# A change to a kernel

A Trainium2 kernel in raw Bass. Each change is traced through the code before it is run; then its result is given, and at the end why.

## The inputs

From the reference program:

~~~python
D_MODEL = 4096
BATCH = 1
SEQ = 256
DEPTH = 1
D_MIX = D_MODEL
MLSTM_WIDTH = D_MIX // 2
MLSTM_HEADS = 4
MLSTM_V_DIM = MLSTM_WIDTH // MLSTM_HEADS
MLSTM_QK_DIM = MLSTM_V_DIM // 2
MLSTM_QK_WIDTH = MLSTM_HEADS * MLSTM_QK_DIM
MLSTM_CHUNK = 64
CONV_WIDTH = 4
NSA_WIDTH = D_MIX - MLSTM_WIDTH
NSA_HEAD_DIM = 128
NSA_HEADS = NSA_WIDTH // NSA_HEAD_DIM
NSA_KV_GROUPS = 4
NSA_HPG = NSA_HEADS // NSA_KV_GROUPS
NSA_KV_WIDTH = NSA_KV_GROUPS * NSA_HEAD_DIM
CMP_BLOCK = 32
CMP_STRIDE = 16
SLC_BLOCK = 64
SLC_TOP_N = 16
WINDOW = 512
QUERY_BLOCK = 64
FORCE_BONUS = 1000.0
REL_BUCKETS = 32
REL_MAX_EXACT = REL_BUCKETS // 2
REL_MAX_DISTANCE = 1024
RMS_EPS = 1e-6
NEG_LOGIT = -1e30
SPLIT_SIZES = (
    MLSTM_QK_WIDTH, MLSTM_QK_WIDTH, MLSTM_WIDTH, MLSTM_WIDTH, MLSTM_WIDTH,
    MLSTM_HEADS, MLSTM_HEADS,
    NSA_WIDTH,
    NSA_KV_WIDTH, NSA_KV_WIDTH,
    NSA_KV_WIDTH, NSA_KV_WIDTH,
    NSA_KV_WIDTH, NSA_KV_WIDTH,
    3 * NSA_HEADS,
    NSA_WIDTH,
)
def setup_inputs(seed: int = 0) -> dict:
    key = jax.random.key(seed)
    ks = jax.random.split(key, 16)
    nrm = jax.random.normal
    f32 = jnp.float32
    return {
        "x": nrm(ks[0], (BATCH, SEQ, D_MODEL), f32),
        "norm_gain": 1.0 + 0.02 * nrm(ks[1], (D_MODEL,), f32),
        "w_in": nrm(ks[2], (D_MODEL, IN_COLS), f32) * D_MODEL ** -0.5,
        "w_conv": nrm(ks[3], (CONV_WIDTH, 2 * MLSTM_QK_WIDTH), f32) * CONV_WIDTH ** -0.5,
        "b_igate": 0.1 * nrm(ks[4], (MLSTM_HEADS,), f32),
        "b_fgate": 3.0 + 0.5 * nrm(ks[5], (MLSTM_HEADS,), f32),
        "mlstm_norm_gain": 1.0 + 0.02 * nrm(ks[6], (MLSTM_WIDTH,), f32),
        "cmp_k_pos": 0.1 * nrm(ks[7], (CMP_BLOCK, NSA_HEAD_DIM), f32),
        "cmp_k_w1": nrm(ks[8], (CMP_BLOCK, NSA_HEAD_DIM, NSA_HEAD_DIM), f32) * (CMP_BLOCK * NSA_HEAD_DIM) ** -0.5,
        "cmp_k_w2": nrm(ks[9], (NSA_HEAD_DIM, NSA_HEAD_DIM), f32) * NSA_HEAD_DIM ** -0.5,
        "cmp_v_pos": 0.1 * nrm(ks[10], (CMP_BLOCK, NSA_HEAD_DIM), f32),
        "cmp_v_w1": nrm(ks[11], (CMP_BLOCK, NSA_HEAD_DIM, NSA_HEAD_DIM), f32) * (CMP_BLOCK * NSA_HEAD_DIM) ** -0.5,
        "cmp_v_w2": nrm(ks[12], (NSA_HEAD_DIM, NSA_HEAD_DIM), f32) * NSA_HEAD_DIM ** -0.5,
        "rel_bias": 0.5 * nrm(ks[13], (REL_BUCKETS, NSA_HEADS), f32),
        "w_out": nrm(ks[14], (D_MIX, D_MODEL), f32) * D_MIX ** -0.5,
        "final_norm_gain": 1.0 + 0.02 * nrm(ks[15], (D_MODEL,), f32),
    }
def setup_inputs(seed=0):
    import zlib
    import numpy as np
    out = dict(_drawn_inputs(seed))
    spreads = {}
    factors = {'norm_gain': 3.787,
     'b_igate': 8.0,
     'mlstm_norm_gain': 7.184,
     'cmp_k_pos': 8.0,
     'cmp_k_w1': 2.716,
     'cmp_k_w2': 2.771,
     'cmp_v_pos': 5.289,
     'final_norm_gain': 2.826}
    for name, (base, spread) in spreads.items():
        noise = np.random.default_rng([zlib.crc32(name.encode()), seed]).standard_normal(out[name].shape)
        drawn = base * np.exp(spread * noise) if base else spread * noise
        out[name] = jnp.asarray(drawn.astype(out[name].dtype))
    for name, factor in factors.items():
        out[name] = (out[name] * factor).astype(out[name].dtype)
    return out
~~~

## The kernel

This version passes the check below. Parts that the changes do not touch are left out, as marked.

~~~python
import math
from contextlib import ExitStack
import numpy as np
import concourse.bass as bass
from concourse import mybir
F32 = mybir.dt.float32
F32R = mybir.dt.float32r
ALU = mybir.AluOpType
ACT = mybir.ActivationFunctionType
AX = mybir.AxisListType.X
P = 128
T = 256
TT = T // P
D = 4096
KT_IN = D // P
BW = 512
PAIRS = KT_IN // 2
RING = 4
# ... lines 19 to 21 left out
GROUPS, HPG, DH = 4, 4, 128
HEADS_A = GROUPS * HPG
N_CMP, CMP_L, CMP_S = 15, 32, 16
BUCKETS = 32
# ... lines 26 to 33 left out
N_IF, N_GATE = 2 * HEADS_M, 3 * HEADS_A
N_SMALL = N_IF + N_GATE
B_KV, B_Q0, B_NSA, B_MLSTM, B_OUT = 0, 6, 7, 15, 30
N_OUT = D // BW
SMALL_PAIRS, CMP_PAIRS = 4, 4
EXTRA = SMALL_PAIRS + 2 * CMP_PAIRS
SMALL_K = KT_IN // SMALL_PAIRS
# ... lines 41 to 51 stand in the diff
NP16 = 16
CPAD = T + NP16
MIX_EARLY, MIX_LATE = PAIRS - 2, 11
# ... lines 55 to 67 left out
def hybrid_layer(nc, x, norm_gain, w_in, w_conv, b_igate, b_fgate, mlstm_norm_gain,
# ... lines 69 to 71 left out
    with ctx:
        def sb(name, cols, dt=F32, parts=P):
            return ctx.enter_context(nc.sbuf_tensor(name, [parts, cols], dt))
        def sem(name):
            return ctx.enter_context(nc.semaphore(name))
        def bank(name):
            return ctx.enter_context(nc.psum_tensor(name, [P, 512], F32))
# ... lines 79 to 86 stand in the diff
        def at(name, kib, cols, dt=F32, parts=P):
            return nc.alloc_sbuf_tensor_at(name, [parts, cols], dt,
                                           offset=arena_start + int(kib * KIB))
        wide = at("wide", 0, TT * D)
        x_nat = wide[:, :].rearrange("p (a d) -> p a d", a=TT)
        mix_a = wide[:, 0:D].rearrange("p (a c) -> p a c", a=TT)
        mix_m = wide[:, D:2 * D].rearrange("p (a c) -> p a c", a=TT)
        res = x_nat
        cin = []
# ... lines 96 to 98 left out
        k_hi, k_lo = [at(n, 16 + 8 * i, 2 * GROUPS * T, F32R)[:, :].rearrange(
            "p (j g t) -> p j g t", j=2, g=GROUPS) for i, n in enumerate(("k_hi", "k_lo"))]
        Z = 32
        stage = at("stage", Z, TT * BW)[:, :].rearrange("p (a c) -> p a c", a=TT)
# ... lines 103 to 118 stand in the diff
        conv_in = at("conv_in", Z + 16, 4 * PADT)[:, :].rearrange("p (c t) -> p c t", t=PADT)
        qk = at("qk", Z + 20.25, 4 * T)[:, :].rearrange("p (c t) -> p c t", t=T)
        qk_sig = flat(ebuf).rearrange("p (c t) -> p c t", t=T)
        qk_hi, qk_lo = [at(n, Z + 24.25 + 4 * i, 4 * T, F32R)[:, :].rearrange(
# ... lines 123 to 128 left out
        wexp = at("wexp", Z + 48.25, 384)
        sw = at("sw", Z + 49.75, 384)
        sw_hi, sw_lo = [at(n, Z + 51.25 + 1.5 * i, 384, F32R) for i, n in enumerate(("sw_hi", "sw_lo"))]
        gain_f = at("gain_f", Z + 16, D)
# ... lines 133 to 138 stand in the diff
        gain_rows = at("gain_rows", Z + 32, P, parts=KT_IN)
        pos_rows = at("pos_rows", Z + 32.5, 2 * P, parts=CMP_L)
        gain_m_rows = at("gain_m_rows", Z + 33.5, P, parts=KT_IN // 2)
        junk = at("junk", Z + 36, 1024)
# ... lines 143 to 149 left out
        diag_mask = c128[:, 2 * P:3 * P]
        o = 3 * P
# ... lines 152 to 157 stand in the diff
        gain_mix = sb("gain_mix", KT_IN)
        pos_t = sb("pos_t", 2 * CMP_L)
        conv_w = sb("conv_w", 16 * 4)
        w2 = sb("w2", 2 * P)
# ... lines 162 to 164 left out
        rstd = sb("rstd", TT)
# ... lines 166 to 168 left out
        def by_head(name, n=HEADS_M):
            return sb(name, TT * n)[:, :].rearrange("p (a n) -> p a n", a=TT)
        small = by_head("small", N_SMALL)
        g_sig = by_head("g_sig", N_GATE)
        f_abs, log_f, f_cum = by_head("f_abs"), by_head("log_f"), by_head("f_cum")
# ... lines 174 to 180 stand in the diff
        rsum = sb("rsum", 3)
        coef = sb("coef", 3)
        den = sb("den", TT)
        ssm = sb("ssm", TT)
# ... lines 185 to 188 left out
        acc = [[bank("acc_a0"), bank("acc_a1")], [bank("acc_b0"), bank("acc_b1")]]
        bx, by, bz, bv = bank("bank_x"), bank("bank_y"), bank("bank_z"), bank("bank_v")
# ... lines 191 to 195 left out
        consts_in = sem("consts_in")
        w_loaded = [sem(f"w_loaded{i}") for i in range(RING)]
        hi_done = sem("hi_done")
        lo_done = sem("lo_done")
        pe_used = sem("pe_used")
        acc0_full = sem("acc0_full")
        acc0_free = sem("acc0_free")
        acc1_free = sem("acc1_free")
# ... lines 204 to 206 left out
        pre_pe, pre_dve, pre_act, pre_pool = [sem(f"pre_{e}") for e in ("pe", "dve", "act", "pool")]
# ... lines 208 to 214 left out
        tr_lo = sem("tr_lo")
        v_split_hi = sem("v_split_hi")
        v_split_lo = sem("v_split_lo")
        s_ready = sem("s_ready")
# ... lines 219 to 224 left out
        o_ready = sem("o_ready")
        o_done = sem("o_done")
        az_e = sem("az_e")
        az_r = sem("az_r")
        az_mul = sem("az_mul")
# ... lines 230 to 235 stand in the diff
        conv_r = sem("conv_r")
        qk_done = sem("qk_done")
# ... lines 238 to 267 left out
        N_CONST = 11
        XC = 512
        T_CK, T_CV, T_SK, T_WK, T_AQ, T_MQK = 0, 1, 2, 3, 4, 8
# ... lines 271 to 276 left out
        def _(sp):
            extra = 0
            def fetch(q, s, parts):
                if not isinstance(q, int) or q >= RING:
                    sp.wait_ge(lo_done, q - RING + 1)
# ... lines 282 to 314 left out
            def extra_pair(q, i):
                s = q % RING
                if i < SMALL_PAIRS:
                    dst = slot_of(s)[:, 0:SMALL_K * N_SMALL].rearrange(
# ... lines 319 to 334 left out
            extra = EXTRA
# ... lines 336 to 356 left out
            for i in range(4):
                cols = slice(i * 1024, (i + 1) * 1024)
                sp.wait_ge(y0_done, i + 1)
                sp.dma_start(y_dram[:, 0, cols], res[:, 0, cols]).then_inc(stored, 16)
                sp.wait_ge(y1_done, i + 1)
                sp.dma_start(y_dram[:, 1, cols], res[:, 1, cols]).then_inc(stored, 16)
            sp.wait_ge(stored, 8 * 16)
        @block.tensor
        def _(pe):
            extra = 0
            def passes(dst, a, b, start, stop):
# ... lines 368 to 386 stand in the diff
            def stream(b, parity, pieces=None):
                free = None
                if not isinstance(b, int) or b >= 2:
                    free = ((acc0_free, b - 1), (acc1_free, b - 1))
# ... lines 391 to 394 left out
            def transpose_stage(event, b):
                pe.wait_ge(acc0_free, b + 1)
                pe.wait_ge(acc1_free, b + 1)
                if not isinstance(event, int) or event > 0:
                    pe.wait_ge(tr_lo, event)
                for cc in range(4):
                    for t in range(TT):
                        o = (cc % 2) * T + t * P
                        last = pe.transpose((bv, bx)[cc // 2][:, o:o + P],
                                            stage[:, t, cc * P:(cc + 1) * P], ident)
                last.then_inc(tr_done, 1)
# ... lines 406 to 415 left out
            def prepare_rows():
                pe.wait_ge(consts_in, 16 * N_CONST)
# ... lines 418 to 422 left out
                for c in range(16):
                    last = pe.transpose(bx[:, 128 + 4 * c:132 + 4 * c],
                                        conv_rows[:, c * P:(c + 1) * P], ident[0:4, 0:4])
                last.then_inc(pre_pe, 1)
# ... lines 427 to 436 stand in the diff
                         ).then_inc(pre_pe, 1)
            x_t(0)
# ... lines 439 to 448 left out
                    prepare_bias(c - 7)
            pe.wait_ge(pre_dve, 2)
# ... lines 451 to 489 stand in the diff
                pe.wait_ge(tr_lo, T_SK + 1)
                pe.matmul(by[:, 0:GROUPS * NP16], w2[:, 0:P], hid[:, 0:GROUPS * NP16],
# ... lines 492 to 497 left out
            def running_sum():
                pe.wait_ge(pre_dve, 8)
# ... lines 500 to 503 left out
            def a_rows():
                pe.wait_ge(pre_dve, 9)
# ... lines 506 to 509 left out
            def m_columns():
                pe.wait_ge(pre_dve, 10)
# ... lines 512 to 515 left out
            def key_block():
                pe.wait_ge(pre_dve, 5)
                transpose_stage(T_SK, 2)
            def window_key_block():
                pe.wait_ge(pre_dve, 11)
# ... lines 521 to 526 left out
            def group_pieces(g):
                def logits(u):
                    hh, t = divmod(u, TT)
                    n = P * (t + 1)
                    q = [m[:, hh, t * P:(t + 1) * P] for m in (q_hi, q_lo)]
                    if u == 0:
                        pe.wait_ge(tr_lo, g + (T_AQ + 1))
                    else:
                        pe.wait_ge(l_done, g * UNITS + u)
# ... lines 536 to 544 stand in the diff
                    pe.wait_ge(p_done, g * UNITS + u + 1)
                    for b in range(2):
                        for s in range(t + 1):
                            pe.transpose(bz[:, (2 * b + s) * P:(2 * b + s + 1) * P],
# ... lines 549 to 555 stand in the diff
                    pe.wait_ge(pt_lo_done, g * UNITS + u + 1)
# ... lines 557 to 568 stand in the diff
                    entries += [(s + 3, lambda u=u: weights_t(u)), (s + 4, lambda u=u: values(u))]
                entries += [(UNIT0 + UNIT_STEP * u, lambda u=u: logits(u)) for u in range(UNITS)]
                return piece_map(*entries)
# ... lines 572 to 585 left out
            def head_pieces(h):
# ... lines 587 to 596 left out
                def numerator():
                    pe.wait_ge(sw_lo_done, h + 1)
                    pe.wait_ge(v_split_lo, h + 3)
                    parts = ((0, 0, 0), (1, 0, 1), (1, 1, 2))
                    for t, s, i in parts:
                        cols = slice(i * P, (i + 1) * P)
# ... lines 603 to 618 left out
            def mix_t(c):
                if c == 0:
                    pe.wait_ge(hm_done, HEADS_M)
                if c < PAIRS // 2:
                    src, col = mix_a, c * 2 * P
                    pe.wait_ge(az_free, GROUPS + 1)
                else:
                    src, col = mix_m, (c - PAIRS // 2) * 2 * P
# ... lines 627 to 651 left out
        def _(act):
            chain = Count()
            extra = 0
            def link(ins):
                chain.n += 1
                ins.then_inc(act_chain, 1)
                act.wait_ge(act_chain, chain.value())
            def split(q, s, turn):
# ... lines 660 to 662 left out
                cols = slice(s * 2 * BW, (s + 1) * 2 * BW)
# ... lines 664 to 682 left out
            def transposed(event, dst):
                act.wait_ge(tr_done, event + 1)
                act.activation(dst(0), tiles(bv[:, :]), ACT.Copy)
                act.activation(dst(1), tiles(bx[:, :]), ACT.Copy).then_inc(tr_hi, 1)
            def staged_values(b, dst):
                act.wait_ge(acc1_free, b + 1)
                act.wait_ge(acc0_free, b + 1)
                act.activation(dst, stage[:, :, :], ACT.Copy).then_inc(v_split_hi, 1)
# ... lines 691 to 702 left out
            def x_hi(c, gain=gain_t, banks=acc[1]):
                act.wait_ge(ht_ready, c + 1)
                if c >= PAIRS:
                    act.wait_ge(pe_used, (B_OUT - 1) * PAIRS + (EXTRA + 1) + c - PAIRS)
                for k in range(2):
                    kk = (2 * c + k) % KT_IN
# ... lines 709 to 713 left out
            act.activation(spare[:, 0:1], gain_t[:, 0:1], ACT.Copy).then_inc(pre_act, 1)
# ... lines 715 to 717 left out
            for dst, src in loads:
                act.dma_start(dst, src).then_inc(consts_in, 16)
            split(1, 1, LOADED)
            split(2, 2, LOADED)
            for c in range(PAIRS):
# ... lines 723 to 728 stand in the diff
                                   ACT.Copy)
                    act.activation(pos_t[:, :], bx[:, 0:2 * CMP_L], ACT.Copy)
                    act.activation(conv_w[:, :], bx[:, 128:192], ACT.Copy).then_inc(pre_act, 1)
                if c == 12:
                    act.wait_ge(pre_dve, 1)
                    act.dma_start(toe_dram.ap(), toe_row[:, :].unsqueeze(1).broadcast_to(
                        [HEADS_A, P, TOE])).then_inc(toe_out, 16)
# ... lines 736 to 741 left out
            act.activation(spare[:, 1:2], gain_t[:, 0:1], ACT.Copy).then_inc(pre_act, 1)
# ... lines 743 to 758 left out
            def exponentials_1():
                act.wait_ge(pre_dve, 5)
                act.activation(hid_e[:, :], hid[:, :], ACT.Exp, scale=-1.0).then_inc(pre_act, 1)
                act.wait_ge(pre_dve, 6)
                act.activation(g_sig[:, :, :], small[:, :, N_IF:], ACT.Exp, scale=-1.0
                               ).then_inc(pre_act, 1)
                link(act.activation(log_f[:, :, :], f_abs[:, :, :], ACT.Exp, scale=-1.0))
                act.activation(log_f[:, :, :], log_f[:, :, :], ACT.Ln, bias=1.0
                               ).then_inc(pre_act, 1)
            def compressed_hi():
                act.wait_ge(pre_pe, 6)
                act.activation(kc_hi[:, :], by[:, 0:GROUPS * NP16], ACT.Copy)
                act.activation(vc_hi[0:N_CMP, :], bz[0:N_CMP, :], ACT.Copy).then_inc(pre_act, 1)
            def e_neg_m_exp():
                act.wait_ge(pre_dve, 11)
                act.activation(e_neg_m[:, :, :], e_neg_m[:, :, :], ACT.Exp, scale=-1.0
                               ).then_inc(pre_act, 1)
            for j, (q, _, _) in enumerate(mixed_block()):
                q += LOOKAHEAD
# ... lines 778 to 790 stand in the diff
            act.wait_ge(v_split_lo, 1)
            take(4, 0, stage[:, 0, :])
# ... lines 793 to 798 left out
            def group_pieces(g, last):
                def exponentials(u):
                    n = P * (u % TT + 1)
                    lg = lgs[u % 2]
                    act.wait_ge(l_done, g * UNITS + u + 1)
# ... lines 804 to 806 left out
                    act.activation(lg[:, 512:512 + N_CMP], lg[:, 512:512 + N_CMP], ACT.Exp,
                                   bias=nmax[:, 0:1], accum_out=rsum[:, 0:1]).then_inc(e_done, 1)
                def weights_hi(u):
# ... lines 810 to 822 stand in the diff
                def gate_exp():
                    act.wait_ge(acc1_free, 2 * g + (B_NSA + 1))
                    act.wait_ge(acc0_free, 2 * g + (B_NSA + 1))
                    act.activation(ebuf[:, :, :], gate_buf[:, :, :], ACT.Exp, scale=-1.0
                                   ).then_inc(az_e, 1)
                def next_bias():
                    act.wait_ge(l_done, g * UNITS + UNITS)
                    act.dma_start(toe[:, :].rearrange("p (h s) -> p h s", s=T),
                                  toe_rows[:, bass.ds(g * HPG + HPG, HPG), :]).then_inc(toe_in, 16)
                entries = [(2, lambda: transposed(g + T_AQ, lambda i: q_hi[:, 2 * i:2 * i + 2, :])),
                           (16, take_gate), (17, gate_exp)]
# ... lines 834 to 841 stand in the diff
            def group(g, last=False):
                b, pieces = 2 * g + B_NSA, group_pieces(g, last)
# ... lines 844 to 851 left out
            def head_pieces(h):
                b = 4 * h + B_MLSTM
                def conv_inputs():
                    act.wait_ge(tr_done, h + (T_MQK + 1))
                    act.activation(conv_in[:, 0:2, 3:PADT], tiles(bv[:, :]),
                                   ACT.Copy).then_inc(tr_hi, 1)
                def conv_exp():
                    act.wait_ge(conv_done, h + 1)
                    act.wait_ge(az_free, GROUPS + 1)
# ... lines 861 to 869 left out
                def qk_hi_part():
                    act.wait_ge(qk_done, h + 1)
                    act.activation(qk_hi[:, :, :], qk[:, :, :], ACT.Copy).then_inc(qk_hi_done, 1)
                def sw_hi_part():
                    act.wait_ge(sw_done, h + 1)
                    act.activation(sw_hi[:, :], sw[:, :], ACT.Copy).then_inc(sw_hi_done, 1)
                def output_gate():
                    act.wait_ge(acc1_free, b + 2)
                    act.wait_ge(acc0_free, b + 2)
# ... lines 879 to 952 left out
            for i in range(4):
                cols = slice(i * 1024, (i + 1) * 1024)
# ... lines 955 to 957 left out
        def _(dve):
            chain = Count()
            extra = 0
            def link(ins):
                chain.n += 1
                ins.then_inc(dve_chain, 1)
                dve.wait_ge(dve_chain, chain.value())
            def lo(q, s):
                dve.wait_ge(hi_done, q + 1)
                cols = slice(s * 2 * BW, (s + 1) * 2 * BW)
# ... lines 968 to 986 left out
            def transposed(event, hi, dst):
# ... lines 988 to 991 left out
                last.then_inc(tr_lo, 1)
# ... lines 993 to 999 left out
            def sigmoid(ready, buf, done, slots):
                flat_buf = flat(buf)
                def piece(i):
# ... lines 1003 to 1005 left out
                    part = flat_buf[:, i * 256:(i + 1) * 256]
# ... lines 1007 to 1016 left out
            def x_lo(c, gain=gain_t, banks=acc[1]):
                dve.wait_ge(ht_hi, c + 1)
                for k in range(2):
                    kk = (2 * c + k) % KT_IN
# ... lines 1021 to 1027 left out
            lo(1, 1)
            lo(2, 2)
            for c in range(PAIRS):
# ... lines 1031 to 1048 stand in the diff
            dve.wait_ge(pre_pool, 1)
            take(0, 0, stage[:, 1, :])
            def positions_lo():
# ... lines 1052 to 1056 left out
                last.then_inc(pre_dve, 1)
            stream(1, {2: [lambda: transposed(T_CK, *two(cin[0], lambda m: m))],
                       6: [positions_lo]})
# ... lines 1060 to 1066 stand in the diff
                for j, bk in enumerate((bx, bv)):
                    last = dve.tensor_scalar(hid[:, j * 64:(j + 1) * 64], bk[:, 0:64],
                                             hid_b[:, j:j + 1], None, ALU.add)
                last.then_inc(pre_dve, 1)
# ... lines 1071 to 1076 stand in the diff
                                             ALU.add)
                link(last)
                dve.scalar_tensor_tensor(f_abs[:, :, :], small[:, :, HEADS_M:N_IF], -1.0,
                                         small[:, :, HEADS_M:N_IF], ALU.mult, ALU.max
                                         ).then_inc(pre_dve, 1)
            def sigmoids():
                dve.wait_ge(pre_act, 5)
                link(dve.tensor_scalar(hid_e[:, :], hid_e[:, :], 1.0, None, ALU.add))
                dve.reciprocal(hid_e[:, :], hid_e[:, :]).then_inc(pre_dve, 1)
                dve.wait_ge(pre_act, 7)
                dve.scalar_tensor_tensor(log_f[:, :, :], small[:, :, HEADS_M:N_IF], 0.0,
                                         log_f[:, :, :], ALU.min, ALU.subtract
                                         ).then_inc(pre_dve, 1)
                link(dve.tensor_scalar(g_sig[:, :, :], g_sig[:, :, :], 1.0, None, ALU.add))
                link(dve.reciprocal(g_sig[:, :, :], g_sig[:, :, :]))
            def decay_columns():
                dve.wait_ge(pre_pe, 7)
                link(dve.tensor_copy(f_cum[:, :, :], bx[:, 0:8].rearrange("p (a h) -> p a h", a=TT)))
                dve.tensor_tensor(a_col[:, :, :], small[:, :, 0:HEADS_M], f_cum[:, :, :],
                                  ALU.subtract).then_inc(pre_dve, 1)
# ... lines 1097 to 1101 left out
            def running_maximum():
                dve.wait_ge(pre_pe, 8)
                link(dve.tensor_copy(a_row[:, :], bx[0:4, 128:128 + T]))
                dve.tensor_tensor_scan(m_row[:, :], a_row[:, :], a_row[:, :], 0.0, ALU.max,
                                       ALU.max).then_inc(pre_dve, 1)
            def stabiliser():
# ... lines 1108 to 1110 left out
                dve.tensor_tensor(e_neg_m[:, :, :], f_cum[:, :, :], m, ALU.add
                                  ).then_inc(pre_dve, 1)
            for j, (q, _, _) in enumerate(mixed_block()):
                q += LOOKAHEAD
# ... lines 1115 to 1129 stand in the diff
            dve.wait_ge(v_split_lo, 1)
            take(4, 0, stage[:, 1, :])
# ... lines 1132 to 1137 left out
            def group_pieces(g):
                def logits(u):
                    hh, t = divmod(u, TT)
                    n = P * (t + 1)
                    lg = lgs[u % 2]
# ... lines 1143 to 1159 stand in the diff
                    lg = lgs[u % 2]
                    dve.wait_ge(e_done, g * UNITS + u + 1)
                    link(dve.reciprocal(coef[:, :], rsum[:, :]))
                    link(dve.tensor_tensor(coef[:, :], coef[:, :], flat(g_sig)[
                        :, bass.ds(3 * (g * HPG + hh) + t * N_GATE, 3)], ALU.mult))
                    for b in range(2):
                        dve.tensor_scalar(halves(lg)[:, b, 0:n], halves(lg)[:, b, 0:n],
                                          coef[:, 1 + b:2 + b], None, ALU.mult)
                    dve.scalar_tensor_tensor(lg[:, 512:512 + N_CMP], lg[:, 512:512 + N_CMP],
                                             coef[:, 0:1], cmp_01[:, t, :], ALU.mult, ALU.mult
                                             ).then_inc(p_done, 1)
                def weights_lo(u):
                    n = P * (u % TT + 1)
# ... lines 1173 to 1179 stand in the diff
                    dve.wait_ge(az_free, g + 1)
                    take(2 * g + B_NSA, 1, gate_buf[:, 1, :])
                entries = [(2, lambda: transposed(g + T_AQ, *two((q_hi, q_lo), lambda m: m))),
                           (16, take_gate)]
# ... lines 1184 to 1190 stand in the diff
            def group(g):
                b, pieces = 2 * g + B_NSA, group_pieces(g)
# ... lines 1193 to 1202 left out
            dve.tensor_copy(m_wide, flat(m_neg).unsqueeze(2)
                            .broadcast_to([P, HEADS_M * TT, P])).then_inc(m_spread, 1)
# ... lines 1205 to 1217 left out
            def head_pieces(h):
                b = 4 * h + B_MLSTM
                def conv_inputs():
                    dve.wait_ge(tr_hi, h + (T_MQK + 1))
                    link(dve.tensor_copy(conv_in[:, 2:4, 3:PADT], tiles(bx[:, :])))
                    dve.memset(spare[:, 2:3], 0.0).then_inc(tr_lo, 1)
# ... lines 1224 to 1306 left out
            def add_residual(n, i, parity, turn):
                cols = bass.ds(n * BW, BW)
# ... lines 1309 to 1339 left out
            for i in range(4):
                cols = slice(i * 1024, (i + 1) * 1024)
# ... lines 1342 to 1344 left out
        def _(pool):
            chain = Count()
            def link(ins):
                chain.n += 1
                ins.then_inc(pool_chain, 1)
                pool.wait_ge(pool_chain, chain.value())
# ... lines 1351 to 1353 left out
            pool.wait_ge(pre_dve, 3)
            rsqrt_mean(rstd, ss, D).then_inc(pre_pool, 1)
# ... lines 1356 to 1362 left out
            pool.wait_ge(pre_dve, 7)
            pool.tensor_tensor(hid[:, :], hid[:, :], hid_e[:, :], ALU.mult
                               ).then_inc(pre_pool, 1)
            def group(g):
# ... lines 1367 to 1370 left out
                pool.wait_ge(o_done, g * UNITS + UNITS)
                dst = mix_a[:, :, bass.ds(g * BW, BW)]
                pool.tensor_tensor(dst, dst, gate_buf[:, :, :], ALU.mult).then_inc(az_free, 1)
# ... lines 1374 to 1393 left out
            with pool.Fori(0, N_OUT) as n:
                pool.wait_ge(sq_done, n + 1)
                for t in range(TT):
                    dst = res[:, t, bass.ds(n * BW, BW)]
                    last = pool.tensor_tensor(dst, dst, gain_f[:, bass.ds(n * BW, BW)], ALU.mult)
# ... lines 1399 to 1405 stand in the diff
    tri = (s <= t).astype(np.float32)
    end = np.arange(N_CMP) * CMP_S + CMP_L - 1
# ... lines 1408 to 1424 left out
def kernel(x, norm_gain, w_in, w_conv, b_igate, b_fgate, mlstm_norm_gain,
# ... lines 1426 to 1438 left out
    for name, a in arrays.items():
        a = np.ascontiguousarray(a)
        feed[f"in_{name}"] = a
        args.append(nc.dram_tensor(f"in_{name}", a.shape, mybir.dt.from_np(a.dtype),
# ... lines 1443 to 1447 left out
~~~

## The check

Each version is built for the chip and then run in the instruction-level simulator with its race detector on. The run must end, and the outputs must be finite and agree with the reference within bounds. A version can fail by a data race, a semaphore race, a deadlock, NaN or inf, wrong values, a read of memory that it has not written, or a refusal by the build. The simulator fills memory that was never written with NaN and refuses most reads of bytes that still belong to an earlier tile.

## Change 1, to the kernel above

~~~diff
--- before.py
+++ after.py
@@ -41,11 +41,12 @@
 CMP_PL = CMP_L // CMP_PAIRS
 MIXED = 2
 def mixed_block():
-    steps = []
+    steps, extras = [], list(range(EXTRA))
     for c in range(PAIRS):
-        if c < EXTRA:
-            steps.append((c, None))
+        if c % 2 == 0 or c >= 2 * SMALL_PAIRS:
+            steps.append((extras.pop(0), None))
         steps.append((None, c))
+    assert not extras
     return [(MIXED * PAIRS + j, *step) for j, step in enumerate(steps)]
 UNIT0, UNIT_STEP, UNITS = 3, 3, HPG * TT
 TOE = 383
@@ -79,8 +80,8 @@
         lhs_hi = sb("lhs_hi", KT_IN * T, F32R)[:, :].rearrange("p (k t) -> p k t", t=T)
         lhs_lo = sb("lhs_lo", KT_IN * T, F32R)[:, :].rearrange("p (k t) -> p k t", t=T)
         w_raw = sb("w_raw", RING * 2 * BW)
-        w_hi = sb("w_hi", RING * 2 * BW, F32R)
-        w_lo = sb("w_lo", RING * 2 * BW, F32R)
+        w_split = sb("w_split", 2 * RING * 2 * BW, F32R)[:, :].rearrange("p (s c) -> p s c", s=2)
+        w_hi, w_lo = w_split[:, 0], w_split[:, 1]
         KIB = 1024
         arena_start = (nc.sbuf_base + 31) // 32 * 32
         sb("arena", (32 * KIB + 55552) // 4)
@@ -103,16 +104,18 @@
         ebuf = at("ebuf", Z + 4, TT * BW)[:, :].rearrange("p (a c) -> p a c", a=TT)
         gate_buf = at("gate_buf", Z + 8, TT * BW)[:, :].rearrange("p (a c) -> p a c", a=TT)
         toe = at("toe", Z + 12, HPG * T)
-        v_hi, v_lo = [at(n, Z + 16 + 8 * i, 2 * TT * BW, F32R)[:, :].rearrange(
-            "p (j a c) -> p j a c", j=2, a=TT) for i, n in enumerate(("v_hi", "v_lo"))]
+        v_split = at("v_split", Z + 16, 2 * 2 * TT * BW, F32R)[:, :].rearrange(
+            "p (s j a c) -> p s j a c", s=2, j=2, a=TT)
+        v_hi, v_lo = v_split[:, 0], v_split[:, 1]
         q_hi, q_lo = [at(n, Z + 32 + 4 * i, HPG * T, F32R)[:, :].rearrange(
             "p (h t) -> p h t", t=T) for i, n in enumerate(("q_hi", "q_lo"))]
         lgs = [at(f"lg{i}", Z + 40 + 2.0625 * i, 512 + NP16) for i in range(2)]
         pt_hi, pt_lo = [at(n, Z + 44.25 + 2 * i, 512, F32R) for i, n in enumerate(("pt_hi", "pt_lo"))]
         pct_hi, pct_lo = [at(n, Z + 48.25 + 0.5 * i, P, F32R)
                           for i, n in enumerate(("pct_hi", "pct_lo"))]
-        vc_hi, vc_lo = [at(n, Z + 49.25 + 2 * i, GROUPS * P, F32R)
-                        for i, n in enumerate(("vc_hi", "vc_lo"))]
+        vc_split = at("vc_split", Z + 49.25, 2 * GROUPS * P, F32R)[:, :].rearrange(
+            "p (s c) -> p s c", s=2)
+        vc_hi, vc_lo = vc_split[:, 0], vc_split[:, 1]
         hm = at("hm", Z + 12, TT * BW)[:, :].rearrange("p (a c) -> p a c", a=TT)
         m_wide = at("m_wide", Z + 12, 8 * P)[:, :].rearrange("p (i m) -> p i m", m=P)
         PADT = T + 3
@@ -133,6 +136,7 @@
         xres = at("xres", Z + 32, 2 * TT * BW)[:, :].rearrange("p (n a c) -> p n a c", n=2, a=TT)
         hot = at("hot", Z + 16, 1024, parts=BUCKETS)
         hot_up, hot_down = hot[:, 0:511], hot[:, 512:512 + TOE]
+        hot_r = at("hot_r", Z + 43, 511, F32R, parts=BUCKETS)
         toe_mask = at("toe_mask", Z + 20, TOE, parts=HEADS_A)
         toe_row = at("toe_row", Z + 22, TOE, parts=HEADS_A)
         conv_rows = at("conv_rows", Z + 24, 16 * P, parts=4)
@@ -152,6 +156,7 @@
         cmp_neg = c128[:, o:o + TT * N_CMP].rearrange("p (a n) -> p a n", a=TT)
         cmp_01 = c128[:, o + TT * N_CMP:o + 2 * TT * N_CMP].rearrange("p (a n) -> p a n", a=TT)
         rb = sb("rb", HEADS_A, parts=BUCKETS)
+        rb_split = sb("rb_split", 2 * HEADS_A, F32R, parts=BUCKETS)
         ones = sb("ones", P)
         ones_r = sb("ones_r", 2, F32R)
         gain_t = sb("gain_t", KT_IN)
@@ -174,7 +179,8 @@
         a_col, e_neg_m = by_head("a_col"), by_head("e_neg_m")
         m_neg = sb("m_neg", TT * HEADS_M)[:, :].rearrange("p (h a) -> p h a", a=TT)
         hid_b = sb("hid_b", 2)
-        kc_hi, kc_lo = [sb(n, GROUPS * NP16, F32R) for n in ("kc_hi", "kc_lo")]
+        kc_split = sb("kc_split", 2 * GROUPS * NP16, F32R)[:, :].rearrange("p (s c) -> p s c", s=2)
+        kc_hi, kc_lo = kc_split[:, 0], kc_split[:, 1]
         bias_c = sb("bias_c", TT * N_CMP * HEADS_A)[:, :].rearrange(
             "p (a n h) -> p a n h", a=TT, h=HEADS_A)
         nmax = sb("nmax", 3)
@@ -230,6 +236,8 @@
         az_free = sem("az_free")
         m_spread = sem("m_spread")
         nm_ready = sem("nm_ready")
+        rb_hi_done = sem("rb_hi_done")
+        rb_lo_done = sem("rb_lo_done")
         nm_done = sem("nm_done")
         conv_done = sem("conv_done")
         conv_e = sem("conv_e")
@@ -368,19 +376,22 @@
                 pe.matmul(dst, a[0], b[0], start=start, stop=False)
                 pe.matmul(dst, a[0], b[1], start=False, stop=False)
                 return pe.matmul(dst, a[1], b[0], start=False, stop=stop)
-            def pair(b, c, parity, free=None, q=None):
-                s = c % RING if q is None else q % RING
-                pe.wait_ge(lo_done, b * PAIRS + (c + extra + 1) if q is None else q + 1)
+            def two_products(dst, n, a, both, start, stop):
+                pe.matmul(dst[:, 0:2 * n], a[0], both, start=start, stop=False)
+                return pe.matmul(dst[:, 0:n], a[1], both[:, 0], start=False, stop=stop)
+            def wide(parity, t, kk, s, k):
+                cols = slice((2 * s + k) * BW, (2 * s + k + 1) * BW)
+                toks = slice(t * P, (t + 1) * P)
+                return passes(acc[parity][t][:, :], (lhs_hi[:, kk, toks], lhs_lo[:, kk, toks]),
+                              (w_hi[:, cols], w_lo[:, cols]), kk == 0, kk == KT_IN - 1)
+            def pair(b, c, parity, free=None):
+                s = c % RING
+                pe.wait_ge(lo_done, b * PAIRS + (c + extra + 1))
                 for t in range(TT):
                     if c == 0 and free is not None:
                         pe.wait_ge(*free[t])
                     for k in range(2):
-                        kk = 2 * c + k
-                        cols = slice((2 * s + k) * BW, (2 * s + k + 1) * BW)
-                        toks = slice(t * P, (t + 1) * P)
-                        last = passes(acc[parity][t][:, :],
-                                      (lhs_hi[:, kk, toks], lhs_lo[:, kk, toks]),
-                                      (w_hi[:, cols], w_lo[:, cols]), kk == 0, kk == KT_IN - 1)
+                        last = wide(parity, t, 2 * c + k, s, k)
                     if c == PAIRS - 1 and t == 0:
                         last.then_inc(acc0_full, 1)
                 last.then_inc(pe_used, 1)
@@ -427,10 +438,12 @@
                 pe.matmul(by[0:HEADS_A, 0:TOE], rb[:, :], hot_down, start=True,
                           stop=True).then_inc(pre_pe, 1)
             def prepare_bias(t):
+                pe.wait_ge(rb_lo_done, 1)
                 for n in range(N_CMP):
                     start = 255 + t * P - (CMP_S * n + CMP_L - 1)
-                    last = pe.matmul((bz, bv)[t][:, n * HEADS_A:(n + 1) * HEADS_A],
-                                     hot_up[:, start:start + P], rb[:, :], start=True, stop=True)
+                    last = pe.matmul((bz, bv)[t][:, 2 * n * HEADS_A:2 * (n + 1) * HEADS_A],
+                                     hot_r[:, start:start + P], rb_split[:, :],
+                                     start=True, stop=True)
                 last.then_inc(pre_pe, 1)
             pe.wait_ge(first_in, 32)
             pe.transpose(bx[:, 0:KT_IN], gain_rows[:, :], ident[0:KT_IN, 0:KT_IN]
@@ -451,39 +464,51 @@
             pe.wait_ge(pre_act, 2)
             stream(1, 1, {1: [lambda: transpose_stage(T_CK, 0)]})
             def small_pair(q, i):
-                pe.wait_ge(lo_done, q + 1)
                 for t in range(TT):
                     for k in range(SMALL_K):
                         kk = i * SMALL_K + k
                         col = (q % RING) * 2 * BW + k * N_SMALL
                         toks = slice(t * P, (t + 1) * P)
-                        last = passes((by, bz)[t][:, 0:N_SMALL],
-                                      (lhs_hi[:, kk, toks], lhs_lo[:, kk, toks]),
-                                      [m[:, col:col + N_SMALL] for m in (w_hi, w_lo)],
-                                      kk == 0, kk == KT_IN - 1)
-                last.then_inc(pe_used, 1)
+                        yield two_products((by, bz)[t][:, :], N_SMALL,
+                                           (lhs_hi[:, kk, toks], lhs_lo[:, kk, toks]),
+                                           w_split[:, :, col:col + N_SMALL],
+                                           kk == 0, kk == KT_IN - 1)
             def compressor_pair(q, j, i):
-                if (j, i) == (0, 0):
-                    pe.wait_ge(tr_lo, T_CV + 1)
-                    pe.wait_ge(pre_dve, 4)
-                pe.wait_ge(lo_done, q + 1)
                 for m in range(CMP_PL):
                     l = i * CMP_PL + m
                     col = (q % RING) * 2 * BW + m * P
                     ins = slice(l, l + CMP_S * (NP16 - 1) + 1, CMP_S)
-                    last = passes((bx, bv)[j][:, 0:5 * NP16],
-                                  [w[:, col:col + P] for w in (w_hi, w_lo)],
-                                  [part[:, :, ins] for part in cin[j]],
-                                  l == 0, l == CMP_L - 1)
+                    yield passes((bx, bv)[j][:, 0:5 * NP16],
+                                 [w[:, col:col + P] for w in (w_hi, w_lo)],
+                                 [part[:, :, ins] for part in cin[j]],
+                                 l == 0, l == CMP_L - 1)
+            transpose_stage(T_CV, 1)
+            narrow = None
+            for q, i, c in mixed_block():
+                if i is not None:
+                    if i == SMALL_PAIRS:
+                        pe.wait_ge(tr_lo, T_CV + 1)
+                        pe.wait_ge(pre_dve, 4)
+                    pe.wait_ge(lo_done, q + 1)
+                    narrow = (small_pair(q, i) if i < SMALL_PAIRS
+                              else compressor_pair(q, *divmod(i - SMALL_PAIRS, CMP_PAIRS)))
+                    left = 2 * SMALL_K if i < SMALL_PAIRS else CMP_PL
+                    share = math.ceil(left / (2 if i < SMALL_PAIRS else 1) / (2 * TT))
+                    continue
+                pe.wait_ge(lo_done, q + 1)
+                for t in range(TT):
+                    if c == 0:
+                        pe.wait_ge((acc0_free, acc1_free)[t], MIXED - 1)
+                    for k in range(2):
+                        kk = 2 * c + k
+                        last = wide(MIXED % 2, t, kk, q % RING, k)
+                        for _ in range(min(share, left)):
+                            narrow_last, left = next(narrow), left - 1
+                            if left == 0:
+                                narrow_last.then_inc(pe_used, 1)
+                    if c == PAIRS - 1 and t == 0:
+                        last.then_inc(acc0_full, 1)
                 last.then_inc(pe_used, 1)
-            transpose_stage(T_CV, 1)
-            for q, i, c in mixed_block():
-                if i is None:
-                    pair(MIXED, c, 0, ((acc0_free, MIXED - 1), (acc1_free, MIXED - 1)), q)
-                elif i < SMALL_PAIRS:
-                    small_pair(q, i)
-                else:
-                    compressor_pair(q, *divmod(i - SMALL_PAIRS, CMP_PAIRS))
             extra = EXTRA
             def compressed():
                 pe.wait_ge(pre_pool, 3)
@@ -536,9 +561,8 @@
                     keys = [m.rearrange("p j g t -> p j (g t)")[:, :, bass.ds(g * T, n)]
                             for m in (k_hi, k_lo)]
                     passes(halves(bx)[:, :, 0:n], q, keys, True, True)
-                    passes(by[:, 0:NP16], q, [m[:, bass.ds(g * NP16, NP16)]
-                                              for m in (kc_hi, kc_lo)],
-                           True, True).then_inc(s_ready, 1)
+                    two_products(by[:, :], NP16, q, kc_split[:, :, bass.ds(g * NP16, NP16)],
+                                 True, True).then_inc(s_ready, 1)
                 def weights_t(u):
                     t = u % TT
                     lg = lgs[u % 2]
@@ -549,7 +573,7 @@
                                          halves(lg)[:, b, s * P:(s + 1) * P], ident)
                     if u:
                         pe.wait_ge(o_done, g * UNITS + u)
-                    pe.transpose(bv[0:N_CMP, P:2 * P], lg[:, 512:512 + N_CMP],
+                    pe.transpose(bv[0:N_CMP, 2 * P:3 * P], lg[:, 512:512 + N_CMP],
                                  ident).then_inc(pt_ready, 1)
                 def values(u):
                     t = u % TT
@@ -557,12 +581,12 @@
                     for b in range(2):
                         for s in range(t + 1):
                             cols = slice((2 * b + s) * P, (2 * b + s + 1) * P)
-                            passes(bv[:, 0:P], (pt_hi[:, cols], pt_lo[:, cols]),
-                                   [m[:, b, s, bass.ds(g * P, P)] for m in (v_hi, v_lo)],
-                                   b == 0 and s == 0, False)
-                    passes(bv[:, 0:P], (pct_hi[0:N_CMP, :], pct_lo[0:N_CMP, :]),
-                           [m[0:N_CMP, bass.ds(g * P, P)] for m in (vc_hi, vc_lo)],
-                           False, True).then_inc(o_ready, 1)
+                            two_products(bv[:, :], P, (pt_hi[:, cols], pt_lo[:, cols]),
+                                         v_split[:, :, b, s, bass.ds(g * P, P)],
+                                         b == 0 and s == 0, False)
+                    two_products(bv[:, :], P, (pct_hi[0:N_CMP, :], pct_lo[0:N_CMP, :]),
+                                 vc_split[0:N_CMP, :, bass.ds(g * P, P)],
+                                 False, True).then_inc(o_ready, 1)
                 entries = [(1, lambda: transpose_stage(g + T_AQ, 2 * g + B_Q0))]
                 for u in range(UNITS):
                     s = UNIT0 + UNIT_STEP * u
@@ -723,6 +747,11 @@
                 if c + 2 < PAIRS:
                     x_hi(c + 2)
                 slot(0, c)
+                if c == 5:
+                    act.wait_ge(consts_in, 16 * N_CONST)
+                    act.activation(hot_r[:, :], hot_up, ACT.Copy)
+                    act.activation(rb_split[:, 0:HEADS_A], rb[:, :], ACT.Copy
+                                   ).then_inc(rb_hi_done, 1)
                 if c == 7:
                     act.wait_ge(pre_pe, 2)
                     act.activation(gain_mix[:, KT_IN // 2:KT_IN], bx[:, 192:192 + KT_IN // 2],
@@ -778,13 +807,11 @@
                 split(q, q % RING, LOADED * (q // RING + 1))
                 if j == 1:
                     transposed(T_CV, lambda i: cin[1][0][:, 2 * i:2 * i + 2, 0:T])
-                if j == 2 * EXTRA + 2:
-                    exponentials_1()
             extra = EXTRA
             act.wait_ge(tr_done, T_CV + 1)
             take(2, 0, stage[:, 0, :])
             stream(3, {2: [lambda: transposed(T_SK, lambda i: k_hi[:, 0, 2 * i:2 * i + 2, :])],
-                       6: [compressed_hi], 14: [e_neg_m_exp]})
+                       1: [exponentials_1], 6: [compressed_hi], 14: [e_neg_m_exp]})
             act.wait_ge(tr_done, T_SK + 1)
             take(3, 1, stage[:, 0, :])
             stream(4, {1: [lambda: staged_values(3, v_hi[:, 0])]})
@@ -810,13 +837,8 @@
                     n = P * (u % TT + 1)
                     act.wait_ge(pt_ready, g * UNITS + u + 1)
                     act.activation(halves(pt_hi)[:, :, 0:n], halves(bz)[:, :, 0:n], ACT.Copy)
-                    act.activation(pct_hi[0:N_CMP, :], bv[0:N_CMP, P:2 * P],
+                    act.activation(pct_hi[0:N_CMP, :], bv[0:N_CMP, 2 * P:3 * P],
                                    ACT.Copy).then_inc(pt_hi_done, 1)
-                def outputs(u):
-                    hh, t = divmod(u, TT)
-                    act.wait_ge(o_ready, g * UNITS + u + 1)
-                    act.activation(mix_a[:, t, bass.ds(g * BW + hh * P, P)], bv[:, 0:P], ACT.Copy
-                                   ).then_inc(o_done, 1)
                 def take_gate():
                     act.wait_ge(az_free, g + 1)
                     take(2 * g + B_NSA, 1, gate_buf[:, 0, :])
@@ -834,8 +856,7 @@
                 for u in range(UNITS):
                     s = UNIT0 + UNIT_STEP * u
                     entries += [(s + 1, lambda u=u: exponentials(u)),
-                                (s + 3, lambda u=u: weights_hi(u)),
-                                (s + 5, lambda u=u: outputs(u))]
+                                (s + 3, lambda u=u: weights_hi(u))]
                 if not last:
                     entries.append((28, next_bias))
                 return piece_map(*entries)
@@ -1031,18 +1052,28 @@
                 if c + 2 < PAIRS:
                     x_lo(c + 2)
                 slot(0, c)
+                if c == 6:
+                    dve.wait_ge(rb_hi_done, 1)
+                    dve.tensor_tensor(rb_split[:, HEADS_A:], rb[:, :],
+                                      rb_split[:, 0:HEADS_A].bitcast(F32), ALU.subtract
+                                      ).then_inc(rb_lo_done, 1)
                 if c == 7:
                     dve.wait_ge(pre_pe, 3)
                     dve.tensor_tensor(toe_row[:, :], by[0:HEADS_A, 0:TOE], toe_mask[:, :], ALU.add
                                       ).then_inc(pre_dve, 1)
                 if c == 10:
                     dve.wait_ge(pre_pe, 5)
+                    parts = [bk[:, 0:N_CMP * 2 * HEADS_A].rearrange(
+                        "p (n s h) -> p n s h", s=2, h=HEADS_A) for bk in (bz, bv)]
                     for t in range(TT):
                         last = dve.tensor_tensor(
-                            bias_c[:, t], (bz, bv)[t][:, 0:N_CMP * HEADS_A].rearrange(
-                                "p (n h) -> p n h", h=HEADS_A),
+                            bias_c[:, t], parts[t][:, :, 0],
                             cmp_neg[:, t, :].unsqueeze(2).broadcast_to([P, N_CMP, HEADS_A]),
                             ALU.add)
+                    link(last)
+                    for t in range(TT):
+                        last = dve.tensor_tensor(bias_c[:, t], bias_c[:, t], parts[t][:, :, 1],
+                                                 ALU.add)
                     last.then_inc(pre_dve, 1)
             dve.wait_ge(pre_act, 3)
             dve.tensor_reduce(ss[:, :], ss8[:, :, :], AX, ALU.add).then_inc(pre_dve, 1)
@@ -1060,7 +1091,7 @@
             dve.wait_ge(tr_done, T_CK + 1)
             take(1, 1, stage[:, 1, :])
             def small_columns():
-                dve.wait_ge(pe_used, MIXED * PAIRS + 2 * EXTRA)
+                dve.wait_ge(pe_used, (MIXED + 1) * PAIRS + EXTRA)
                 for j, bk in enumerate((bx, bv)):
                     last = dve.tensor_copy(hid_b[:, j:j + 1], bk[:, 64:65])
                 link(last)
@@ -1071,6 +1102,11 @@
                 for t in range(TT):
                     last = dve.tensor_scalar(small[:, t, :], (by, bz)[t][:, 0:N_SMALL],
                                              rstd[:, t:t + 1], None, ALU.mult)
+                link(last)
+                for t in range(TT):
+                    last = dve.scalar_tensor_tensor(
+                        small[:, t, :], (by, bz)[t][:, N_SMALL:2 * N_SMALL], rstd[:, t:t + 1],
+                        small[:, t, :], ALU.mult, ALU.add)
                 link(last)
                 for t in range(TT):
                     last = dve.tensor_tensor(small[:, t, 0:N_IF], small[:, t, 0:N_IF], b_if[:, :],
@@ -1115,15 +1151,11 @@
                 lo(q, q % RING)
                 if j == 1:
                     transposed(T_CV, *two(cin[1], lambda m: m))
-                if j == 2 * EXTRA + 1:
-                    small_columns()
-                if j == 2 * EXTRA + 3:
-                    sigmoids()
             extra = EXTRA
             dve.wait_ge(tr_done, T_CV + 1)
             take(2, 0, stage[:, 1, :])
             stream(3, {2: [lambda: transposed(T_SK, *two((k_hi, k_lo), lambda m: m[:, 0]))],
-                       6: [decay_columns], 9: [running_maximum], 12: [stabiliser]})
+                       0: [small_columns], 3: [sigmoids], 6: [decay_columns], 9: [running_maximum], 12: [stabiliser]})
             dve.wait_ge(tr_done, T_SK + 1)
             take(3, 1, stage[:, 1, :])
             stream(4, {1: [lambda: staged_values(0, v_hi[:, 0], v_lo[:, 0])]})
@@ -1143,17 +1175,26 @@
                     if u == 0:
                         dve.wait_ge(toe_in, g * 16 + 16)
                     dve.wait_ge(s_ready, g * UNITS + u + 1)
+                    lg_c = lg[:, 512:512 + N_CMP]
                     dve.scalar_tensor_tensor(
+                        lg_c, by[:, 0:N_CMP], DH ** -0.5,
+                        bias_c[:, t, :, bass.ds(g * HPG + hh, 1)].rearrange("p n o -> p (n o)"),
+                        ALU.mult, ALU.add)
+                    link(dve.scalar_tensor_tensor(
                         halves(lg)[:, :, 0:n], halves(bx)[:, :, 0:n], DH ** -0.5,
                         toe[:, (hh + 1) * T - n:(hh + 1) * T].unsqueeze(1)
-                        .broadcast_to([P, 2, n]), ALU.mult, ALU.add)
-                    link(dve.scalar_tensor_tensor(
-                        lg[:, 512:512 + N_CMP], by[:, 0:N_CMP], DH ** -0.5,
-                        bias_c[:, t, :, bass.ds(g * HPG + hh, 1)].rearrange("p n o -> p (n o)"),
-                        ALU.mult, ALU.add))
+                        .broadcast_to([P, 2, n]), ALU.mult, ALU.add))
+                    link(dve.scalar_tensor_tensor(lg_c, by[:, NP16:NP16 + N_CMP], DH ** -0.5, lg_c,
+                                                  ALU.mult, ALU.add))
                     dve.tensor_reduce(nmax[:, 1:3], halves(lg)[:, :, 0:n], AX, ALU.max, negate=True)
                     dve.tensor_reduce(nmax[:, 0:1], lg[:, 512:512 + N_CMP], AX, ALU.max,
                                       negate=True).then_inc(l_done, 1)
+                def outputs(u):
+                    hh, t = divmod(u, TT)
+                    dve.wait_ge(o_ready, g * UNITS + u + 1)
+                    out_ = mix_a[:, t, bass.ds(g * BW + hh * P, P)]
+                    link(dve.tensor_copy(out_, bv[:, 0:P]))
+                    dve.tensor_tensor(out_, out_, bv[:, P:2 * P], ALU.add).then_inc(o_done, 1)
                 def weights(u):
                     hh, t = divmod(u, TT)
                     n = P * (t + 1)
@@ -1173,7 +1214,7 @@
                     dve.wait_ge(pt_hi_done, g * UNITS + u + 1)
                     dve.tensor_tensor(halves(pt_lo)[:, :, 0:n], halves(bz)[:, :, 0:n],
                                       halves(pt_hi)[:, :, 0:n].bitcast(F32), ALU.subtract)
-                    dve.tensor_tensor(pct_lo[0:N_CMP, :], bv[0:N_CMP, P:2 * P],
+                    dve.tensor_tensor(pct_lo[0:N_CMP, :], bv[0:N_CMP, 2 * P:3 * P],
                                       pct_hi[0:N_CMP, :].bitcast(F32), ALU.subtract
                                       ).then_inc(pt_lo_done, 1)
                 def take_gate():
@@ -1184,7 +1225,7 @@
                 gate = sigmoid((az_e, g + 1), ebuf, az_r, (19, 22, 25, 28))
                 for u in range(UNITS):
                     s = UNIT0 + UNIT_STEP * u
-                    entries += [(s + 2, lambda u=u: weights(u)),
+                    entries += [(s + 5, lambda u=u: outputs(u)), (s + 2, lambda u=u: weights(u)),
                                 (s + 3, lambda u=u: weights_lo(u))]
                 entries += [(UNIT0 + UNIT_STEP * u, lambda u=u: logits(u)) for u in range(UNITS)]
                 return piece_map(*entries, *gate)
@@ -1399,7 +1440,7 @@
                 last.then_inc(gained, 1)
             pool.wait_ge(ssf_sum, 1)
             rsqrt_mean(fr, ss, D).then_inc(fr_done, 1)
-GROUP_LINKS = 3 * UNITS + 1
+GROUP_LINKS = 5 * UNITS + 1
 HEAD_LINKS = 1 + 3 + 1 + 4 + 1 + 1
 def shape_constants():
     s, t = np.arange(P)[:, None], np.arange(P)[None, :]
~~~

### Trace

1. The hunks in order.
- `mixed_block`: places 12 extra pairs among 16 wide pairs.
- `w_split`, `v_split`, `vc_split`, `kc_split`: join hi and lo buffers as views.
- `hot_r` at Z+43, `rb_split`, semaphores `rb_hi_done` and `rb_lo_done`: new.
- PE: `two_products`, `wide`, a `pair` without `q`, `prepare_bias` on `rb_split`, generators for the narrow pairs, and a mixed loop that interleaves them; `pe_used` increments move.
- PE group: logits, values and the transposed weights use `bv[:, 0:2P]` and `bv[0:15, 2P:3P]`.
- ACT: `hot_r`/`rb_split` writes at c=5, `exponentials_1` moved to stream 3, `outputs` removed.
- DVE: `rb_split` low half, bias halves summed, `small_columns` and `sigmoids` moved, a second addition in the logits, `outputs` added.
- `GROUP_LINKS` 3 to 5 per unit.

2. Does the new schedule use every extra pair? c = 0, 2, 4, 6 give four and c = 8 to 15 give eight, so 12 = `EXTRA`. The assert holds. The first entries are q=32 (extra 0), q=33 (wide 0), q=34 (wide 1), q=35 (extra 1), q=36 (wide 2). Slots with `RING = 4` are 0, 1, 2, 3, 0. The last entries are q=58 (extra 11) and q=59 (wide 15).

3. Do the generators run out exactly? `SMALL_K` = 32/4 = 8, so `left` = 16 and `share` = ceil(16/2/4) = 2. A wide pair makes four inner trips, hence eight narrow yields; two wide pairs give 16. For a compressor pair `left` = 8, `share` = 2, and one wide pair consumes it. No `StopIteration` and no leftover.

4. `pe_used` formerly rose once per q in q order. What is its order now? Before block 2 it stands at 32. For q=32 the loop only waits for `lo_done` >= 33 and creates a generator. During wide 0 (q=33) eight yields of q=32 are issued, `left` becomes 8, and the trip ends with `last.then_inc(pe_used, 1)`: the count becomes 33. At that moment q=33 is consumed, but eight yields of q=32 have not been issued. They come in wide 1 (q=34), still reading `w_split[:, :, col:col + N_SMALL]` with `col = (q % RING) * 2 * BW + k * N_SMALL`, slot 0.

5. The end of wide 1: the last `wide` call is issued, then two more yields, the second carrying `narrow_last.then_inc(pe_used, 1)`. Only afterwards does `last.then_inc(pe_used, 1)` run in Python, yet it attaches to the wide matmul issued before those yields. So in execution the count reaches 34 at the last wide matmul of q=34, and 35 at the last yield of q=32. Slot 0 is truly free only at 35.

6. What uses that count? `split(q, s, turn)` on ACT writes the slot of `w_hi`, and `lo(q, s)` on DVE writes `w_lo` after `dve.wait_ge(hi_done, q + 1)`. The body of `split` around its wait is left out. The unchanged protocol frees slots by a count of pairs: `x_hi` waits for `(B_OUT - 1) * PAIRS + (EXTRA + 1) + c - PAIRS`, exactly the count that says pair c-16 of the preceding block was used, and `fetch` waits for `lo_done` >= `q - RING + 1`, also exact. A slot wait of that kind for q=36 is `pe_used` >= 33. Under it ACT may rewrite slot 0 when wide 0 completes, while eight yields of q=32 still have to read it.

7. Could another printed wait hold ACT or DVE back? The mixed loops call `split(q, q % RING, LOADED * (q // RING + 1))` and `lo(q, q % RING)` with q already advanced by `LOOKAHEAD`. The only other waits there belong to j == 1, on T_CV, whose stage transposes the PE issues before the loop. The load of q=36 needs only the raw slot, hence `lo_done` >= 33, long met. PE itself waits only for `lo_done` 35 before wide 1. Nothing ties the split of q=36 to the later yields of q=32. A slack of one more count (34) would still precede the last two yields; a slack of two would be needed.

8. Middle trip, c=8: the compressor pair finishes within the same wide pair, but its last two yields follow the wide matmul that raises the count first. The first of the two increments again stands where the narrow pair's release stood, with the narrow reads pending. The displacement recurs for all 12 extras. The last is the same: q=58 ends after the increment of q=59, though the total is 32 + 28 = 60 and `small_columns` waits for `(MIXED + 1) * PAIRS + EXTRA` = 60, which is correct.

9. The narrow accumulations: `two_products` writes columns 0:112 of `by`/`bz` with hi against both parts, then adds lo times hi into 0:56. The first matmul at kk == 0 starts the bank; the Trainium skill's PSUM page says a first matmul clears the written bits of the whole bank, and no second group starts in these banks meanwhile. The wide groups use the `acc` banks. `small_columns` adds the 56:112 half. Sound.

10. Bias: ACT at c=5 writes `hot_r` and the high `rb_split`, raising `rb_hi_done`; DVE at c=6 waits for it and writes the low half, raising `rb_lo_done`; PE waits for that in `prepare_bias`. Columns reach 15·32 = 480, within 512. `hot_r` occupies Z+43 to about Z+45, away from `junk` (Z+36 to Z+40) and the rows buffers. The reading of `rb_split` comes after both writers.

11. Group: transposed compressed weights now lie in columns 256:384 of `bv`, clear of the 0:256 products. PE waits for `o_done` before unit u's transpose into `bv` for u > 0, and DVE's `outputs` raises it after both reads. The copy to `mix_a` is linked before the addition. Links: two in logits, two in `weights`, one in `outputs`, matching 5 per unit. Each vector instruction takes one PSUM input.

12. Moved pieces: `small_columns` in stream 3 at 0 raises `pre_dve` 5 and 6; ACT's `exponentials_1` at 1 waits for these, and `sigmoids` at 3 waits for `pre_act` 5 and 7. The key block waits for `pre_dve` 5 before overwriting `bv` and `bx`. Order holds.

13. Forecast: the out-of-order `pe_used` increments are the fault. An ACT write of slot 0 for q=36 (and DVE's for the low part) is unordered with PE's reads for q=32, and the detector would report that before any value is compared. The reservation is the unseen wait in `split`, which only a looser count of two or more would rescue.

Verdict before the run: it fails with a data race (chance of passing: 10 in 100).

### Result

The version failed with a data race.

~~~text
RaceCondition: Single-core race (core 0)
WRITE(w_split) without proper synchronization with prior op READ(w_split) which is PE instruction #547, but this WRITE is only synchronized with PE instructions through #539.
Prior Instruction I-2221 :  PE Matmult out=[dt.float32@bank_z_set:[[512, 128], [1, 112]]] in=[dt.float32r@w_split_set:[[8192, 128], [4096, 2], [1, 56]], dt.float32r@lhs_hi_set+128:[[8192, 128], [1, 128]]] start_tensor_calc=True stop_tensor_calc=False tile_size=(128, 128) tile_position=(0, 0) 
Current Instruction I-7938 : ACT Activation wait:S[w_loaded0]>=320 out=[dt.float32r@w_split_set:[[8192, 128], [1, 1024]]] in=[dt.float32@w_raw_set:[[4096, 128], [1, 1024]], 0, 1, 0] func=ActivationFunctionType.Copy  update:S[hi_done]++1
~~~

## Trying a fix

Steps 4 to 8 found this fault. PE instruction #547 is a `small_pair` product reading `w_split` into `bank_z`; the ACT copy I-7938 (a `split` write) is ordered only through #539. `pe_used` must rise in q order, so the first wide pair's release has to wait for the narrow pair before it.

~~~diff
--- before.py
+++ after.py
@@ -373,6 +373,8 @@
         def _(pe):
             extra = 0
-            def passes(dst, a, b, start, stop):
-                pe.matmul(dst, a[0], b[0], start=start, stop=False)
+            def passes(dst, a, b, start, stop, pay=False):
+                first = pe.matmul(dst, a[0], b[0], start=start, stop=False)
+                if pay:
+                    first.then_inc(pe_used, 1)
                 pe.matmul(dst, a[0], b[1], start=False, stop=False)
                 return pe.matmul(dst, a[1], b[0], start=False, stop=stop)
@@ -380,9 +382,9 @@
                 pe.matmul(dst[:, 0:2 * n], a[0], both, start=start, stop=False)
                 return pe.matmul(dst[:, 0:n], a[1], both[:, 0], start=False, stop=stop)
-            def wide(parity, t, kk, s, k):
+            def wide(parity, t, kk, s, k, pay=False):
                 cols = slice((2 * s + k) * BW, (2 * s + k + 1) * BW)
                 toks = slice(t * P, (t + 1) * P)
                 return passes(acc[parity][t][:, :], (lhs_hi[:, kk, toks], lhs_lo[:, kk, toks]),
-                              (w_hi[:, cols], w_lo[:, cols]), kk == 0, kk == KT_IN - 1)
+                              (w_hi[:, cols], w_lo[:, cols]), kk == 0, kk == KT_IN - 1, pay)
             def pair(b, c, parity, free=None):
                 s = c % RING
@@ -484,5 +486,5 @@
                                  l == 0, l == CMP_L - 1)
             transpose_stage(T_CV, 1)
-            narrow = None
+            narrow, owed = None, False
             for q, i, c in mixed_block():
                 if i is not None:
@@ -502,12 +504,17 @@
                     for k in range(2):
                         kk = 2 * c + k
-                        last = wide(MIXED % 2, t, kk, q % RING, k)
                         for _ in range(min(share, left)):
                             narrow_last, left = next(narrow), left - 1
                             if left == 0:
                                 narrow_last.then_inc(pe_used, 1)
+                        pay = owed and left == 0
+                        last = wide(MIXED % 2, t, kk, q % RING, k, pay)
+                        owed = owed and not pay
                     if c == PAIRS - 1 and t == 0:
                         last.then_inc(acc0_full, 1)
-                last.then_inc(pe_used, 1)
+                if left:
+                    owed = True
+                else:
+                    last.then_inc(pe_used, 1)
             extra = EXTRA
             def compressed():
~~~

Count 33 now follows the last read of q=32, 34 comes on the next wide matmul for q=33, and 35 ends q=34. A compressor pair is released just before its wide pair. The total stays 60. Holding three pairs in a ring of four should not deadlock, since q=36 needs 33 and q=37 needs 34, both given by the end of q=34. Left-out waits and a fault hidden behind this race remain the risk. Chance of passing: 83 in 100.

The patched version passed the check.

The run confirms that the race is gone with the interleaving kept; it was not made on a chip. The patch cures the fault. It gives up the release of q=33, 36, 39 and 42 at the end of their own reads: each slot is held until the first matmul of the last `wide` call of the next wide pair. That q=36 needs 33 and q=37 needs 34 rests on the left-out wait in `split`, a likely reading. No other printed place needs mending.

## Why change 1 failed

The rule is the code's slot protocol: a `pe_used` count frees one slot and has to mean that every earlier q has been read. A chip has the same need, since the Trainium skill's architecture page calls unsynchronised access to the same memory a real hazard; it could take wrong weights (not run). Before the change each pair was issued whole, in q order, with its increment on its own last matmul.

The trace in hindsight. The forecast was right. Steps 4 to 6 decided it.

Step 4 is false in "eight yields of q=32 have not been issued": the increment that makes 33 sits on wide 0's last matmul, which precedes the seventh and eighth yields, so ten remain at that point. Step 5 saw this attachment for wide 1 only. Step 6 repeats the count in "eight yields of q=32 still have to read it"; ten do. Step 1 is also false where it puts the logits in `bv`: they write `bx` and `by`, and of the three only the values and the transposed compressed weights use `bv`. Nothing in the forecast rests on that.

Steps 6, 7 and 13 rested on the left-out `pe_used` wait in `split`. The message's "only synchronized with PE instructions through #539" settles it: the write was ordered only up to wide 0's last matmul. The race stopped the first run in block 2, before the group code of step 11 and before any value was compared, so that run tested neither that step nor the bias values of step 10. The patched version leaves both unchanged and passed.

To carry over. When work on one ring slot is interleaved with work on another and both raise one counting semaphore, list the increments in the order of the instructions that carry them, and check that each count that a wait names still comes only after the reads which that wait has to cover.
